# A change to a kernel

A Trainium2 kernel in raw Bass. Each change is traced through the code before it is run; then its result is given, and at the end why.

## The inputs

From the reference program:

~~~python
D_MODEL = 1024
BATCH = 1
SEQ = 2048
DEPTH = 1
D_LRU = D_MODEL // 2
D_CM = D_MODEL - D_LRU
D_MIX = D_LRU + D_CM
LRU_HEADS = 8
LRU_HEAD_DIM = D_LRU // LRU_HEADS
CM_GROUPS = 8
CONV_SHORT = 4
CONV_LONG = 31
LRU_C = 8.0
D_FF = ((8 * D_MODEL + 3 * 256 - 1) // (3 * 256)) * 256
D_IN = 2 * D_LRU + 2 * D_CM
EPS = 1e-6
kernel_name = "hymba_style_rglru_conformer_hybrid"
_drawn_inputs = setup_inputs
def setup_inputs(seed: int = 0) -> dict:
    key = jax.random.key(seed)
    ks = jax.random.split(key, 24)
    f32 = jnp.float32
    def nrm(k, shape, fan_in, scale=1.0):
        return jax.random.normal(k, shape, f32) * (scale * fan_in ** -0.5)
    def gain(k, shape):
        return 1.0 + 0.05 * jax.random.normal(k, shape, f32)
    def bias(k, shape):
        return 0.02 * jax.random.normal(k, shape, f32)
    u = jax.random.uniform(ks[9], (DEPTH, D_LRU), f32, 0.9, 0.999)
    a0 = u ** (1.0 / LRU_C)
    lru_lambda = jnp.log(a0) - jnp.log1p(-a0)
    return {
        "x": jax.random.normal(ks[0], (BATCH, SEQ, D_MODEL), f32),
        "norm_mix": gain(ks[1], (DEPTH, D_MODEL)),
        "w_in": nrm(ks[2], (DEPTH, D_MODEL, D_IN), D_MODEL),
        "conv4_w": nrm(ks[3], (DEPTH, CONV_SHORT, D_LRU), CONV_SHORT),
        "conv4_b": bias(ks[4], (DEPTH, D_LRU)),
        "gate_a_w": nrm(ks[5], (DEPTH, LRU_HEADS, LRU_HEAD_DIM, LRU_HEAD_DIM), LRU_HEAD_DIM),
        "gate_a_b": bias(ks[6], (DEPTH, D_LRU)),
        "gate_x_w": nrm(ks[7], (DEPTH, LRU_HEADS, LRU_HEAD_DIM, LRU_HEAD_DIM), LRU_HEAD_DIM),
        "gate_x_b": bias(ks[8], (DEPTH, D_LRU)),
        "lru_lambda": lru_lambda,
        "dw31_w": nrm(ks[10], (DEPTH, CONV_LONG, D_CM), CONV_LONG),
        "dw31_b": bias(ks[11], (DEPTH, D_CM)),
        "cm_ln_g": gain(ks[12], (DEPTH, D_CM)),
        "cm_ln_b": bias(ks[13], (DEPTH, D_CM)),
        "out_norm_lru": gain(ks[14], (DEPTH, D_LRU)),
        "out_norm_cm": gain(ks[15], (DEPTH, D_CM)),
        "w_out": nrm(ks[16], (DEPTH, D_MIX, D_MODEL), D_MIX, 0.5),
        "norm_ffn": gain(ks[17], (DEPTH, D_MODEL)),
        "w_gate": nrm(ks[18], (DEPTH, D_MODEL, D_FF), D_MODEL),
        "w_up": nrm(ks[19], (DEPTH, D_MODEL, D_FF), D_MODEL),
        "w_down": nrm(ks[20], (DEPTH, D_FF, D_MODEL), D_FF, 0.5),
        "norm_final": gain(ks[21], (D_MODEL,)),
    }
def setup_inputs(seed=0):
    import zlib
    import numpy as np
    out = dict(_drawn_inputs(seed))
    spreads = {}
    factors = {'gate_a_b': 8.0,
     'gate_x_b': 8.0,
     'dw31_b': 4.316,
     'cm_ln_g': 2.988,
     'cm_ln_b': 8.0,
     'out_norm_lru': 4.092,
     'out_norm_cm': 3.473,
     'norm_ffn': 3.088}
    for name, (base, spread) in spreads.items():
        noise = np.random.default_rng([zlib.crc32(name.encode()), seed]).standard_normal(out[name].shape)
        drawn = base * np.exp(spread * noise) if base else spread * noise
        out[name] = __import__('jax').numpy.asarray(drawn.astype(out[name].dtype))
    for name, factor in factors.items():
        out[name] = (out[name] * factor).astype(out[name].dtype)
    return out
~~~

## The kernel

This version passes the check below. Parts that the changes do not touch are left out, as marked.

~~~python
from contextlib import ExitStack
import concourse.bass as bass
from concourse import mybir
ALU = mybir.AluOpType
ACT = mybir.ActivationFunctionType
F32 = mybir.dt.float32
F32R = mybir.dt.float32r
BF16 = mybir.dt.bfloat16
P = 128
TILE = 512
KIB = 1024
EPS = 1e-6
LRU_C = 8.0
SCRATCH = 1024
def hybrid_block(nc, x, norm_mix, w_in, conv4_w, conv4_b, gate_a_w, gate_a_b, gate_x_w, gate_x_b,
                 lru_lambda, dw31_w, dw31_b, cm_ln_g, cm_ln_b, out_norm_lru, out_norm_cm,
                 w_out, norm_ffn, w_gate, w_up, w_down, norm_final, out):
    S, D = x.shape[1], x.shape[2]
    CH = conv4_b.shape[1]
    NJ = CH // P
    KD = D // P
    KH = KD // 2
    F = w_gate.shape[2]
    TAPS4, TAPS31 = conv4_w.shape[1], dw31_w.shape[1]
    HALF = 2 * TILE
    NH = S // HALF
    NS = HALF // TILE
    NT = S // P
    TPH = HALF // P
    UNITS = NH * NJ
    PPAIRS = 2 * UNITS
# ... lines 32 to 37 stand in the diff
    outr = out.rearrange("a (t p) d -> (a t) p d", p=P)
    w_in_r = w_in.rearrange("a (k p) n -> p (a k) n", p=P)
# ... lines 40 to 43 left out
    R_DW, R_DWB = 0, TAPS31
    R_C4 = R_DWB + 1
    R_C4B = R_C4 + TAPS4
    R_BA, R_BX, R_LAM, R_LNG, R_LNB, R_ONL, R_ONC = range(R_C4B + 1, R_C4B + 8)
# ... lines 48 to 54 stand in the diff
    with ExitStack() as ctx:
        base = (nc.sbuf_base + 63) // 64 * 64
        def at(name, shape, dt, offset):
            return nc.alloc_sbuf_tensor_at(name, shape, dt, offset=base + offset)
        def sem(name):
            return ctx.enter_context(nc.semaphore(name))
        h_hi = at("h_hi", [P, KD, HALF], F32R, 0)
        h_lo = at("h_lo", [P, KD, HALF], F32R, 32 * KIB)
        wo_hi = at("wo_hi", [P, KD, D], F32R, 0)
        wo_lo = at("wo_lo", [P, KD, D], F32R, 32 * KIB)
        a_lo = [at(f"a_lo{n}", [P, KH, TILE], F32R, (64 + 8 * n) * KIB) for n in range(7)]
        a_raw = [at(f"a_raw{n}", [P, KH, TILE], F32, (64 + 8 * n) * KIB) for n in range(7)]
# ... lines 67 to 77 left out
        quad = at("quad", [P, 4, TILE], F32, 136 * KIB)
# ... lines 79 to 86 left out
        x2 = [at(f"x2_{t}", [P, D], F32, o * KIB) for t, o in enumerate(x2_at)]
        gfin = at("gfin", [P, D], F32, 200 * KIB)
        junk2 = at("junk2", [P, D], BF16, 214 * KIB)
        w_hi = [at(f"w_hi{s}", [P, 2, KD, P], F32R, (64 + 16 * s) * KIB) for s in range(2)]
        w_lo = [at(f"w_lo{s}", [P, 2, KD, P], F32R, (72 + 16 * s) * KIB) for s in range(2)]
# ... lines 92 to 94 left out
        c_lo = at("c_lo", [P, HALF], F32R, 116 * KIB)
        prod = [at(f"prod{n}", [P, HALF], F32, o * KIB) for n, o in enumerate((180, 112))]
# ... lines 97 to 103 stand in the diff
        sg = at("sg", [P, HALF], F32, 156 * KIB)
        dst = [at(f"dst{s}", [P, HALF], F32, (160 + 4 * s) * KIB) for s in range(2)]
        y_raw = [at(f"y_raw{n}", [P, KD, P], F32, o * KIB) for n, o in enumerate((90, 112, 144, 148, 156, 160))]
        y_hi = [at(f"y_hi{n}", [P, KD, P], F32R, int(o * KIB)) for n, o in enumerate((104, 120, 152, 160, 188.125, 128))]
        y_lo = [at(f"y_lo{n}", [P, KD, P], F32R, o * KIB) for n, o in enumerate((96, 124, 156, 164, 180, 132))]
        xt = [at(f"xt{s}", [P, D], F32, o * KIB) for s, o in enumerate((168, 172, 176, 160, 164, 200, 208, 212))]
# ... lines 110 to 113 left out
        row = [at(f"row{n}", [P, D], F32, (168 + 4 * n) * KIB) for n in range(4)]
# ... lines 115 to 120 left out
        hn = [at(f"hn{s}", [P, D], F32, (208 + 4 * s) * KIB) for s in range(2)]
# ... lines 122 to 128 left out
        ident = small("ident", P)
# ... lines 130 to 155 left out
        SPP = len(CHUNKS)
# ... lines 157 to 175 left out
        ps = [ctx.enter_context(nc.psum_tensor(f"ps{b}", [P, TILE], F32)) for b in range(4)]
        acc = ctx.enter_context(nc.psum_tensor("acc", [P, HALF], F32))
        ps += [acc[:, 0:TILE], acc[:, TILE:HALF]]
        ps += [ctx.enter_context(nc.psum_tensor(f"ps{b}", [P, TILE], F32)) for b in (6, 7)]
        ps = [b[:, :] for b in ps]
# ... lines 181 to 200 left out
        s_wlo = sem("w_lo_ready")
# ... lines 202 to 231 left out
        s_nstd = sem("ln_std")
# ... lines 233 to 238 left out
        s_rsty = sem("rms_lru_read")
# ... lines 240 to 244 left out
        s_ylo = sem("y_lo_ready")
# ... lines 246 to 256 stand in the diff
        s_ald = [sem(f"a_loaded{n}") for n in range(7)]
# ... lines 258 to 273 left out
        s_qld = sem("quad_loaded")
# ... lines 275 to 288 left out
        FIRST_APART = 1
# ... lines 290 to 301 left out
        DIRECT = (0, TPH // 2, TPH // 2 + 1)
        TURNED = {3: (0, 1), 4: (2, 3)}
# ... lines 304 to 324 left out
        def aux_x(g):
            return g if g < TPH else g + NS * (NJ - 1)
        def aux_g(u, st):
            return (TPH if u < NJ - 1 else NT) + NS * u + st
# ... lines 329 to 332 left out
        def yb(w):
            return 4 + w if w < 2 else (w + 1) % 2 if w < TPH else 2 + w % 2
        def from_sbuf(w):
# ... lines 336 to 341 stand in the diff
        def w_loaded(q):
            return s_w[q % 2], 32 * (q // 2 + 1) + (16 if q % 2 else -16)
        def turn_bank(g, b):
            return ps[6 + b] if g >= TPH or g % 2 == 0 else ps[2 + b] if g < TPH // 2 else ps[4 + b]
        def w_out_loaded(n):
            q = PPAIRS + n
# ... lines 348 to 353 left out
        def _(sp_):
# ... lines 355 to 357 left out
            def load_pair(q):
                u, which = divmod(q, 2)
                j = u % NJ
                if q >= 2:
                    sp_.wait_ge(s_wlo, FIRST_APART + q - 1)
# ... lines 363 to 383 left out
            sp_.dma_start(g_row[:, :], norm_mix.broadcast_to([P, D])).then_inc(s_gmix, 16)
            rows = [(dw31_w[0], R_DW, TAPS31), (dw31_b, R_DWB, 1), (conv4_w[0], R_C4, TAPS4), (conv4_b, R_C4B, 1),
# ... lines 386 to 410 left out
            def load_w_out(n):
                if n < 2:
                    sp_.wait_ge(s_wlo, FIRST_APART + PPAIRS + n - 1)
# ... lines 414 to 421 left out
            def load_y(w):
# ... lines 423 to 425 left out
                if w in DIRECT:
                    for half in (slice(0, NJ // 2), slice(NJ // 2, NJ)):
                        sp_.dma_start(y_raw[yb(w)][:, half], y_scr[half, :, cols].rearrange("j p s -> p j s")
# ... lines 429 to 431 left out
                sp_.dma_start(y_raw[yb(w)][:, NJ:KD], d_scr[:, :, cols].rearrange("j p s -> p j s")).then_inc(s_yl[w % 2], 16)
# ... lines 433 to 436 left out
            def store_x2(w):
                sp_.wait_ge(s_hn, w + 1)
# ... lines 439 to 449 stand in the diff
                lo, hi = (slice(0, KH), slice(KH, KD))
                if i is None:
# ... lines 452 to 454 left out
                for n, (k, c) in enumerate(((hi, 0), (lo, 0), (hi, 1), (lo, 1))):
                    sp_.dma_start(m_raw[b][:, n], source[:, k, cols[c]]).then_inc(s_mraw[b], 16)
            load_raw(2)
            load_raw(3)
            for u in range(UNITS):
# ... lines 460 to 467 left out
                elif u == UNITS - 1:
# ... lines 469 to 471 left out
                    sp_.wait_ge(s_pair[3], PPAIRS - 1)
# ... lines 473 to 495 left out
            sp_.wait_ge(s_wlo, FIRST_APART + PPAIRS + 3)
            sp_.dma_start(g_row[:, :], norm_ffn.broadcast_to([P, D])).then_inc(s_gmix, 16)
# ... lines 498 to 509 left out
            for w in range(NT):
# ... lines 511 to 522 left out
                if w == 4:
                    sp_.wait_ge(s_ylo, max(DIRECT) + 1)
# ... lines 525 to 529 left out
                for turned in TURNED.get(w, (w - 1,) if 5 <= w < NT - 1 else ()):
                    store_h2(turned)
# ... lines 532 to 543 stand in the diff
            load_matrix(1)
            for w in (NT - 2, NT - 1):
                sp_.wait_ge(s_outf[2], w + 1)
                sp_.wait_ge(s_outf[3], w + 1)
                sp_.dma_start(x2_scr[w], row[w % 4][:, :]).then_inc(s_x2st[w % 2], 16)
# ... lines 549 to 556 stand in the diff
                    sp_.dma_start(hs_scr[n, :, k], quad[:, source]).then_inc(s_qst, 16)
            def store_operand(m, h, i, at_step):
                step = FI * h + at_step
                source, done = {3: (gt[h][:, 0, 0:TILE], (s_fm, 3 * step + 1)), 4: (gt[h][:, 1, TILE:HALF], (s_fm, 3 * step + 3)),
# ... lines 561 to 563 left out
                sp_.wait_ge(*done)
                sp_.dma_start(f_scr[m, i, :, h].rearrange("a p s -> (a p) s") if not isinstance(i, int)
                              else f_scr[m, i, :, h], source).then_inc(s_fst[m - 1], 16)
# ... lines 567 to 574 left out
                    load_matrix(b, i + 1) if not isinstance(i, int) else load_matrix(2 * (i + 1) + b)
            for h in range(NH):
# ... lines 577 to 584 stand in the diff
                        k = QUADS.index(i)
                        if k:
# ... lines 587 to 596 left out
                if h + 1 < NH:
                    next_matrices(h, FI - 1, FI - 1)
# ... lines 599 to 607 stand in the diff
            def load_step(j):
                p, k = STEPS[j]
                m, (c0, c1) = DOWN_ORDER[p], CHUNKS[k]
                if p == 0 or k == 0:
                    sp_.wait_ge(s_fst[m - 1], 16 * (NH * FI - (j < 3)))
                if j >= 2:
                    sp_.wait_ge(s_dlo, 2 * (j - 1))
                sp_.dma_start(f_raw[j % 2][:, 0:c1 - c0].rearrange("p c (h s) -> p c h s", h=NH),
                              f_scr[m, c0:c1].rearrange("c p h s -> p c h s")).then_inc(s_dld[j % 2], 16)
                for n, (r, dh) in enumerate(WD[m][:2]):
# ... lines 618 to 633 left out
            sp_.wait_ge(s_f21, NH * FI)
# ... lines 635 to 650 left out
            sp_.dma_start(outr[row_tile(NB - 1, 0)][:, TILE:D], last_row[:, TILE:D]).then_inc(s_ost, 16)
# ... lines 652 to 655 left out
        def _(pool):
            g = nc.gpsimd
            g.memset(ident[:, :], 0.0).then_inc(s_init, 1)
# ... lines 659 to 669 left out
            def split_lo(q):
                pool.wait_ge(s_whi, FIRST_APART + q + 1)
                g.tensor_tensor(w_lo[q % 2][:, :, :, :], w_raw[q % 2][:, :, :, :], f32(w_hi[q % 2][:, :, :, :]),
                                ALU.subtract).then_inc(s_wlo, 1)
# ... lines 674 to 676 left out
            for e in range(2):
# ... lines 678 to 680 left out
                g.tensor_tensor(w_lo[0][:, e], w_raw[0][:, e], f32(w_hi[0][:, e]), ALU.subtract).then_inc(s_wlo, 1)
# ... lines 682 to 722 left out
            def fold(m, what):
                into = ny[m] if what == "lru" else nsq[m]
                source = nd[m] if what == "mean" else into
                pool.wait_ge(*{"mean": (s_nld[m], 32), "lru": (s_sqy, m + 1), "var": (s_sq, m + 1),
                               "cm": (s_sq2, m + 1)}[what])
                g.tensor_tensor(into[:, 0:2], source[:, 0:2], source[:, 2:4], ALU.add).then_inc(s_fold, 1)
# ... lines 729 to 740 left out
            for u in range(UNITS):
# ... lines 742 to 754 left out
                if u == UNITS - 1:
                    pool.wait_ge(s_conv4, UNITS)
                    y_lo_part(0)
                    pool.wait_ge(s_wlo, FIRST_APART + PPAIRS + WOQ)
# ... lines 759 to 811 left out
            def hidden(m, i, n, h):
                c, st, source, what = ((0, 0, y2s, "11"), (1, 0, u2s, "12"), (1, 1, p5s, "22"))[n]
                tile = gt[h][:, c, st * TILE:(st + 1) * TILE]
                pool.wait_ge(s_c, summed_quarter(m, what))
# ... lines 816 to 822 stand in the diff
                        continue
                    if waits:
                        pool.wait_ge(s_qs, 4 * k + waits)
                    g.tensor_tensor(quad[:, into], quad[:, x1], quad[:, x2_], op).then_inc(s_qs, 1)
            def gate_block(m, i, first=False, k=None, behind=None):
                if behind is None:
# ... lines 829 to 832 left out
                if k is not None:
# ... lines 834 to 881 left out
            pool.wait_ge(s_fsd, 2 * NH * FI)
# ... lines 883 to 888 left out
        def _(act):
# ... lines 890 to 895 left out
            def split_hi(q):
# ... lines 897 to 899 left out
                a.copy(w_hi[q % 2][:, :, :, :], w_raw[q % 2][:, :, :, :]).then_inc(s_whi, 1)
            def x_std(g):
                act.wait_ge(*x_loaded(g))
                step(a.activation(junk[:, :], xt[xb(g)][:, :], ACT.Square, accum_out=ssq[:, g:g + 1]))
                a.activation(rstd[:, g:g + 1], ssq[:, g:g + 1], ACT.Sqrt, bias=eps[:, 0:1], scale=1.0 / D).then_inc(s_std, 1)
            def x_hi(g):
                i = g % TPH
                for b in range(2):
                    act.wait_ge(s_aux_done[b], aux_x(g) + 1)
                    if g == TPH and b == 0:
                        act.wait_ge(s_pair[1], PPAIRS // NH)
                    if g == TPH + TPH // 2 and b == 0:
                        act.wait_ge(s_pair[3], PPAIRS // NH)
# ... lines 913 to 920 left out
            def norm_std(m, bank):
                act.wait_ge(s_var, m + 1)
                a.activation(nrs[m][:, :], ps[bank], ACT.Sqrt, bias=eps[:, 0:1]).then_inc(s_nstd, 1)
            def norm_rms_lru(m, bank):
                act.wait_ge(s_rm2, m + 1)
                a.activation(rms[:, 8 * m:8 * m + 8:2], ps[bank][:, 0:4], ACT.Sqrt, bias=eps[:, 0:1]).then_inc(s_rsty, 1)
# ... lines 927 to 941 stand in the diff
                s = u % 2
                cols = slice(st * TILE, (st + 1) * TILE)
                done = 2 * u + (1 if first else 2)
                act.wait_ge(s_pair[2 * st], done)
                if first:
# ... lines 947 to 949 left out
                    a.copy(glu[s][:, PAD31 + st * TILE:PAD31 + (st + 1) * TILE], ps[2 * st]).then_inc(s_free[2 * st], 1)
                else:
                    if st == 0 and u >= 1:
                        act.wait_ge(s_prod, (TAPS4 - 1) * u)
                    a.copy(xl[:, PAD4 + st * TILE:PAD4 + (st + 1) * TILE], ps[2 * st]).then_inc(s_free[2 * st], 1)
# ... lines 955 to 967 left out
                act.wait_ge(s_pair[2 * st + 1], done)
                if first:
                    if u >= 1:
                        act.wait_ge(s_glu, (NS + 1) * (u - 1) + st + 1)
                    a.activation(sg[:, cols], ps[2 * st + 1], ACT.Sigmoid).then_inc(s_free[2 * st + 1], 1)
                else:
                    if st == 0 and u >= 2:
                        act.wait_ge(s_yst[s], 16 * (u // 2))
                    a.activation(gel[s][:, cols], ps[2 * st + 1], ACT.Gelu_apprx_tanh).then_inc(s_free[2 * st + 1], 1)
# ... lines 977 to 1001 left out
            def gates(u, tiles=range(NS)):
                j = u % NJ
                for st in tiles:
# ... lines 1005 to 1008 left out
                    a.activation(decay_of(u)[:, cols], ps[6], ACT.Sigmoid, bias=col(j, R_BA)).then_inc(s_rr, 1)
# ... lines 1010 to 1012 left out
                    a.activation(ib[:, cols], ps[7], ACT.Sigmoid, bias=col(j, R_BX)).then_inc(s_ir, 1)
# ... lines 1014 to 1031 left out
            def w_out_hi(n):
                act.wait_ge(*w_out_loaded(n))
                if n == 0:
                    act.wait_ge(s_pair[3], PPAIRS)
# ... lines 1036 to 1039 left out
            def c_split(u):
# ... lines 1041 to 1043 left out
                a.copy(c_hi[:, :], cv[u % 2][:, :]).then_inc(s_chi, 1)
            def y_split(w):
# ... lines 1046 to 1048 left out
                elif w == 1:
                    act.wait_ge(s_wlo, FIRST_APART + PPAIRS + 1)
# ... lines 1051 to 1054 left out
                if w in DIRECT:
# ... lines 1056 to 1058 left out
                    a.copy(y_hi[yb(w)][:, NJ:KD], late).then_inc(s_yhi, 1)
                else:
                    a.copy(y_hi[yb(w)][:, :, :], y_raw[yb(w)][:, :, :]).then_inc(s_yhi, 1)
# ... lines 1062 to 1080 left out
            a.copy(gw_hi[:, :, :, :], gw_raw[:, :, :, :]).then_inc(s_gws, 1)
# ... lines 1082 to 1131 left out
            y_split(2)
            gate_functions(UNITS - 1)
# ... lines 1134 to 1148 stand in the diff
                a.activation(rstd[:, w:w + 1], ssq[:, w:w + 1], ACT.Sqrt, bias=eps[:, 0:1], scale=1.0 / D
                             ).then_inc(s_std2, 1)
            def a_high(n):
                a.copy(a_hi[n][:, :, :], a_raw[n][:, :, :]).then_inc(s_ahi, 1)
            def raw_hi(m, b, count):
                act.wait_ge(s_mraw[b], 64 * count)
                a.copy(b_hi[b][:, :, :, :], m_raw[b][:, 0:3]).then_inc(s_mhi, 1)
            def sums_hi(m, b):
                act.wait_ge(s_t, 4 * m + 4)
                a.copy(t_hi[b][:, :, :, :], t_sum[b][:, :, :, :]).then_inc(s_mhi, 1)
            row_std(0)
            root(UNITS - 1)
            norm_rms_lru(1, 7)
            norm_std(1, 6)
# ... lines 1163 to 1170 stand in the diff
                    norm_rms_cm(1, 5)
# ... lines 1172 to 1180 stand in the diff
                        if m == 2:
                            norm_rms_lru(m, 4)
                    if w - first == 3:
                        norm_swish(m)
                    if w - first == 4:
                        norm_rms_cm(m, 5)
                if w == NT - 1:
                    act.wait_ge(s_sum0, 4)
                    act.wait_ge(s_out[1], NT)
                    a_high(2)
# ... lines 1191 to 1204 stand in the diff
            act.wait_ge(s_out[3], NT)
            BANK_Y, BANK_Z, BANK_X = ps[4], ps[0], (ps[5], ps[1])
# ... lines 1207 to 1216 left out
            def copy_y(m, i, b, first=False):
# ... lines 1218 to 1222 left out
                a.copy(y2s[:, :], BANK_Y).then_inc(s_copy, 1)
            def copy_p5(m, i, b, first=False):
# ... lines 1225 to 1227 left out
                elif not first:
                    act.wait_ge(s_fm, 3 * i)
                a.copy(p5s[:, :], BANK_Z).then_inc(s_copy, 1)
            def copy_u2(m, i, b, first=False):
# ... lines 1232 to 1234 left out
                elif not first:
# ... lines 1236 to 1242 stand in the diff
                    act.wait_ge(s_pr[6], m)
# ... lines 1244 to 1249 left out
                if starts is None:
# ... lines 1251 to 1265 stand in the diff
            def up_block(m, i, h, first=False, ends=None):
# ... lines 1267 to 1286 left out
            def chunks_hi(j, f_free=None, wd_free=None):
# ... lines 1288 to 1291 left out
                a.copy(f_hi[j % 3][:, 0:n], f_raw[j % 2][:, 0:n]).then_inc(s_dhi, 1)
# ... lines 1293 to 1296 left out
                a.copy(wd_hi[j % 3][:, 0:n], wd_raw[j % 2][:, 0, 0:n]).then_inc(s_dhi, 1)
# ... lines 1298 to 1325 left out
            a.activation(rms[:, 0:1], ssq[:, 0:1], ACT.Identity, bias=eps[:, 0:1], scale=1.0 / D).then_inc(s_std2, 1)
# ... lines 1327 to 1333 left out
            a.activation(last_row[:, TILE:D], last_row[:, TILE:D], ACT.Copy, scale=rstd[:, NT - 1:NT]).then_inc(s_std2, 1)
        @block.vector
        def _(dve):
# ... lines 1337 to 1359 left out
            def parameters():
                dve.wait_ge(s_part, 2)
                v.tensor_copy(par[:, :], ps[3][:, 0:NJ * NR]).then_inc(s_parc, 1)
# ... lines 1363 to 1416 left out
            def norm_inverse(m):
                dve.wait_ge(s_nstd, m + 1)
# ... lines 1419 to 1442 left out
            def w_out_lo(n):
                dve.wait_ge(s_whi, FIRST_APART + PPAIRS + n + 1)
# ... lines 1445 to 1449 left out
                ins.then_inc(s_wlo, 1)
# ... lines 1451 to 1516 left out
            def conv31(u):
# ... lines 1518 to 1521 left out
                done = {}
# ... lines 1523 to 1529 left out
                for n in range(EVENS):
# ... lines 1531 to 1539 left out
                    dve.wait_ge(s_dve, done["even"])
                    counted("even", v.scalar_tensor_tensor(out=even, in0=t[:, k:k + HALF:2], scalar=col(j, R_DW + k),
                                                           in1=even, op0=ALU.mult, op1=ALU.add))
                    if k + 1 < TAPS31:
                        dve.wait_ge(s_dve, done["odd"])
# ... lines 1545 to 1551 left out
                dve.wait_ge(s_dve, done["even"])
                v.scalar_tensor_tensor(out=d[:, 2:HALF:2], in0=even[:, 1:TILE], scalar=bias, in1=d[:, 1:HALF - 1:2],
                                       op0=ALU.add, op1=ALU.add)
                counted("first", v.scalar_tensor_tensor(out=d[:, 0:1], in0=even[:, 0:1], scalar=bias,
                                                        in1=odd_halo[:, j:j + 1], op0=ALU.add, op1=ALU.add))
                dve.wait_ge(s_dve, done["first"])
# ... lines 1558 to 1562 left out
                for n in range(EVENS // 2):
                    beside(u, EVENS + 1 + n)
                    k = 2 * n
                    dve.wait_ge(s_dve, done["even" if n else "both"])
# ... lines 1567 to 1570 left out
                    else:
                        dve.wait_ge(s_dve, done["odd"])
# ... lines 1573 to 1576 left out
                dve.wait_ge(s_dve, done["odd"])
# ... lines 1578 to 1583 left out
            def a_low(h, n):
                dve.wait_ge(s_ahi, 7 * h + n + 1)
                v.tensor_tensor(a_lo[n][:, :, :], a_raw[n][:, :, :], f32(a_hi[n][:, :, :]), ALU.subtract
                                ).then_inc(s_alo_dve, 1)
            def first_half_sum(n):
# ... lines 1589 to 1595 stand in the diff
                                ).then_inc(s_sum0, 1)
            def weight_sum(m, b, n, loaded=None):
# ... lines 1598 to 1610 left out
            def row_scaled(w):
                dve.wait_ge(s_std2, w + 1)
                step(v.reciprocal(rstd[:, w:w + 1], rstd[:, w:w + 1]))
                if w == 0:
                    dve.wait_ge(s_gmix, 48)
# ... lines 1616 to 1624 stand in the diff
                        norm_centre(m, 4)
                    if w - first == 2:
                        norm_scale(m)
            for w in range(NT):
# ... lines 1629 to 1631 left out
                elif w > 2:
                    add_row(w, first_weight_sums if w == NT - 1 else lambda: norm_between(w))
# ... lines 1634 to 1642 stand in the diff
                if w in SUM_AT:
                    for n in range(2):
                        first_half_sum(2 * SUM_AT.index(w) + n)
            BANK_X = (ps[5], ps[1])
# ... lines 1647 to 1656 left out
            def sum12(m, i, b, h, first=False):
# ... lines 1658 to 1661 left out
                v.tensor_tensor(u2s[:, :] if b else gt[h][:, 1, 0:TILE], u2s[:, :], ps[0], ALU.add).then_inc(s_c, 1)
# ... lines 1663 to 1694 left out
            def matrix_block(m, i, b, h, first=False, count=None, last=False, early=(), late=(), second=False):
                if first and not b:
# ... lines 1697 to 1701 left out
                    dve.wait_ge(s_hn, NT)
# ... lines 1703 to 1706 left out
                else:
# ... lines 1708 to 1719 left out
                    if not b:
                        f_sum(2, i - 1, h, second)
# ... lines 1722 to 1727 stand in the diff
                    f_sum(0, i, h, first and h == 0)
# ... lines 1729 to 1802 left out
            v.tensor_tensor(last_row[:, TILE:D], last_row[:, TILE:D], gfin[:, TILE:D], ALU.mult).then_inc(s_fsq, 1)
# ... lines 1804 to 1813 left out
        def _(pe):
            def product(bank, lhs, rhs, chunks, start=True, stop=True, before=None, more=False):
                for n, c in enumerate(chunks):
# ... lines 1817 to 1821 left out
                    mm = pe.matmul(bank, lhs[1](c), rhs[0](c), start=False, stop=last, skip_group_check=more)
                return mm
            def pair(whi, wlo, hhi, hlo, used, tile_ready=None, turn=None):
                for st in range(NS):
# ... lines 1826 to 1828 left out
                    for e in range(2):
                        if used is not None:
                            pe.wait_ge(s_free[2 * st + e], used)
                        product(ps[2 * st + e],
                                (lambda k: whi[:, e, k], lambda k: wlo[:, e, k]),
                                (lambda k: hhi[:, k, cols], lambda k: hlo[:, k, cols]),
                                range(KD), before=turn and (lambda k: turn(st, e, k))).then_inc(s_pair[2 * st + e], 1)
            def turn_x(g):
                pe.wait_ge(s_xn, g + 1)
                for b in range(2):
# ... lines 1839 to 1842 left out
                    for k in range(4):
                        c = (4 * b + k) * P
                        mm = pe.transpose(turn_bank(g, b)[:, k * P:(k + 1) * P], xt[xb(g)][:, c:c + P], ident[:, :])
                    mm.then_inc(s_aux_done[b], 1)
            def free_aux(b, use):
                turned = sum(aux_x(g) < use for g in range(NT))
                gates = sum(aux_g(u, st) < use for u in range(UNITS) for st in range(NS))
                if turned:
                    pe.wait_ge(s_hlo, 2 * (turned - 1) + b + 1)
# ... lines 1852 to 1861 left out
            def norm_rows(m, what, bank, done):
                tile, chunks = summed(m, what)
                for j in range(chunks):
                    mm = pe.matmul(ps[bank], mean_w[:, :], tile[:, j], start=j == 0, stop=j == chunks - 1)
                mm.then_inc(done, 1)
            def norm_columns(m, what, bank, done):
                tile, chunks = summed(m, what)
                for t in range(TILE // P):
                    for j in range(chunks):
                        mm = pe.matmul(ps[bank][:, t:t + 1], tile[:, j, t * P:(t + 1) * P], mean_w[:, 0:1],
                                       start=j == 0, stop=j == chunks - 1)
                mm.then_inc(done, 1)
# ... lines 1874 to 1886 left out
            for b in range(2):
                mm = pe.matmul(ps[4 + b], ones[0:1, :], g_line[:, b * TILE:(b + 1) * TILE], start=True, stop=True)
            mm.then_inc(s_part, 1)
# ... lines 1890 to 1893 left out
            def turn_parameters():
                pe.wait_ge(s_par, 16 * 11)
                for j in range(NJ):
                    mm = pe.transpose(ps[3][:, j * NR:(j + 1) * NR], par_rows[0:NR, j * P:(j + 1) * P], ident[0:NR, 0:NR])
                mm.then_inc(s_part, 1)
            def project(q):
                h, r = divmod(q, 2 * NJ)
                pe.wait_ge(s_wlo, q + 1 if q == 0 else FIRST_APART + q + 1)
                def tiles(st):
                    pe.wait_ge(s_hlo, 2 * (h * TPH + (st + 1) * TILE // P) - (q == st == 0))
                    if q == 0 and st == 1:
                        pe.wait_ge(s_parc, 1)
                def turn(st, e, k):
# ... lines 1907 to 1916 left out
                    if q == 0 and (st, e, k) == (0, 0, KH):
                        pe.wait_ge(s_hlo, TPH)
                    if q == 0 and (st, e, k) == (0, 1, 0):
                        pe.wait_ge(s_wlo, FIRST_APART + 1)
# ... lines 1921 to 1928 left out
            def gates_ready(u):
# ... lines 1930 to 1934 left out
                if u == N0 + 1:
                    pe.wait_ge(s_rsty, 1)
                    pe.wait_ge(s_nstd, 1)
# ... lines 1938 to 1955 left out
            pe.wait_ge(s_free[3], PPAIRS)
# ... lines 1957 to 1973 stand in the diff
                if w == 4:
                    pe.wait_ge(s_conv31, UNITS)
                    norm_sums_cm(1, 5)
                for m, first in NORM_STEP.items():
                    if w - first == 4:
                        pe.wait_ge(s_nstd, m + 1)
                        norm_sums_cm(m, 5)
            def norm_steps(w):
                for m, first in NORM_STEP.items():
                    if w - first == 1:
                        pe.wait_ge(*((s_conv31, UNITS) if m == 2 else (s_rsty, m)))
# ... lines 1985 to 1994 left out
            for w in range(NT):
                b = yb(w)
                pe.wait_ge(s_ylo, w + 1)
                for group in range(2):
                    if group:
                        norm_sums(w)
                    if w == 0:
                        pe.wait_ge(s_wlo, FIRST_APART + PPAIRS + WOQ // 2 * (group + 1))
                    for dh in range(2):
# ... lines 2004 to 2009 left out
                        elif e == 3:
                            gates_tile(UNITS - 1, 1)
                            pe.wait_ge(s_dc, 2)
                        product(ps[e],
# ... lines 2014 to 2016 left out
                if w == 1:
                    free_aux(1, AUX_USES)
# ... lines 2019 to 2026 stand in the diff
                    if (new_half, n) in A_LO_POOL:
# ... lines 2028 to 2034 left out
                elif n == 1:
# ... lines 2036 to 2047 left out
                product(BANKS[b][n], (lambda k: whi[b][:, c, k], lambda k: wlo[b][:, c, k]),
                        (lambda k: a_hi[n][:, k], lambda k: a_lo[n][:, k]), range(KH), start=n < 3, more=n >= 3
                        ).then_inc(s_pr[n], 1)
            def two_matrices(m, i, new_half=None, first=False, last=False, next_half=None, between=None):
                for b in range(2):
                    for n in range(1, 6):
                        if between and not b:
                            between(n)
                        matrix_product(n, m + b, i, b, None if b else new_half, first)
                    if b == 0:
                        matrix_product(0, m + 1, i, 1, None, first)
                    elif not last:
# ... lines 2060 to 2067 stand in the diff
            pe.wait_ge(s_rsty, 4)
            pe.wait_ge(s_rsts, 4)
            matrix_product(0, 0, 0, 0, 0, first=True)
            two_matrices(0, 0, new_half=0, first=True, between=last_rows)
            for h in range(NH):
# ... lines 2073 to 2076 left out
                two_matrices(MH * (h + 1) - 2, FI * (h + 1) - 1, last=h + 1 == NH, next_half=None if h else 1)
            DOWN = (2, 3, 6, 7, 4, 5, 0, 1)
            def down_product(j, e, first, last):
                c0, c1 = step_chunks(j)
                s, rows = j % 3, slice(e * P, (e + 1) * P)
# ... lines 2082 to 2084 left out
            def down_step(j):
                p, k = STEPS[j]
                pe.wait_ge(s_dlo, 2 * j + 2)
                for e in range(NB):
                    if j == 0 and e == 4:
                        pe.wait_ge(s_f21, NH * FI)
                    if p and k == 0:
                        pe.wait_ge(s_downf, NB * (p - 1) + e + 1)
                    mm = down_product(j, e, k == 0, k == SPP - 1)
                    if k == SPP - 1:
                        mm.then_inc(s_down, 1)
                if k < SPP - 1:
                    mm.then_inc(s_down, 1)
# ... lines 2098 to 2102 left out
            for e in range(NB):
                mm = down_product(last - 1, e, False, False)
                if e == 0:
                    mm.then_inc(s_down, 1)
# ... lines 2107 to 2125 left out
~~~

## The check

Each version is built for the chip and then run in the instruction-level simulator with its race detector on. The run must end, and the outputs must be finite and agree with the reference within bounds. A version can fail by a data race, a semaphore race, a deadlock, NaN or inf, wrong values, a read of memory that it has not written, or a refusal by the build. The simulator fills memory that was never written with NaN and refuses most reads of bytes that still belong to an earlier tile.

## Change 1, to the kernel above

~~~diff
--- before.py
+++ after.py
@@ -32,6 +32,8 @@
     FI = F // P // 2
     WOQ = KD // 2
     HD = gate_a_w.shape[2]
+    SQ = 32
+    SQS = P // SQ
     PAD4, PAD31 = TAPS4 - 1, TAPS31 - 1
     assert D == 2 * CH == 1024 and F % (2 * P) == 0 and S == NH * HALF and NH == 2
     xr = x.rearrange("a (t p) d -> (a t) p d", p=P)
@@ -48,7 +50,7 @@
     NR = R_ONC + 1
     d_scr = nc.dram_tensor("d_scr", [NJ, P, S], F32).ap()
     y_scr = nc.dram_tensor("y_scr", [NJ, P, S], F32).ap()
-    h2_scr = nc.dram_tensor("h2_scr", [NH, P, KD, HALF], F32).ap()
+    h2_scr = nc.dram_tensor("h2_scr", [NH, SQ, KD, SQS, HALF], F32).ap()
     hs_scr = nc.dram_tensor("hs_scr", [4, P, KD // 2, TILE], F32).ap()
     f_scr = nc.dram_tensor("f_scr", [8, FI, P, NH, TILE], F32).ap()
     x2_scr = nc.dram_tensor("x2_scr", [NT, P, D], F32).ap()
@@ -97,7 +99,7 @@
         gw_hi = at("gw_hi", [P, NJ, 2, P], F32R, 120 * KIB)
         gw_lo = at("gw_lo", [P, NJ, 2, P], F32R, 124 * KIB)
         w_raw = [at(f"w_raw{s}", [P, 2, KD, P], F32, o * KIB) for s, o in enumerate((128, 136, 200, 208))]
-        h2t = [at(f"h2t{s}", [P, KD, P], F32, (136 + 4 * s) * KIB) for s in range(2)]
+        h2t = [at(f"h2t{s}", [P, D // SQ, SQ], F32, o * KIB) for s, o in enumerate((136, 140, 184, 188))]
         uw = [at(f"uw{n}", [P, HALF], F32, o * KIB) for n, o in enumerate((144, 184))]
         su = at("su", [P, HALF], F32, 148 * KIB)
         ib = at("ib", [P, HALF], F32, 152 * KIB)
@@ -246,11 +248,10 @@
         s_out = [sem(f"out_bank_done{b}") for b in range(4)]
         s_outf = [sem(f"out_bank_read{b}") for b in range(4)]
         s_xr = [sem(f"residual_loaded{n}") for n in range(4)]
-        s_tr = [sem(f"turned{b}") for b in range(2)]
         s_std2 = sem("std2_ready")
         s_hn = sem("hn_ready")
-        s_h2c = sem("h2_copied")
-        s_h2st = [sem(f"h2_stored{n}") for n in range(2)]
+        s_turned = sem("hn_squares_turned")
+        s_h2st = [sem(f"h2_stored{n}") for n in range(4)]
         s_x2st = [sem(f"x2_stored{n}") for n in range(2)]
         s_a0 = sem("first_half_loaded")
         s_sum0 = sem("first_half_sums")
@@ -336,6 +337,10 @@
             m = w // (TILE // P)
             first = w % (TILE // P)
             return m, nd[m][:, :, first * P:(first + 1) * P]
+        def hb(w):
+            return w % 4 if w < TPH else w % 2
+        def h2_stores(n, rows):
+            return 16 * SQS * sum(hb(w) == n for w in range(rows))
         def decay_of(u):
             return uw[u // (UNITS - 1)]
         AUX_USES = NT + NS * UNITS
@@ -439,11 +444,15 @@
                 sp_.dma_start(x2_scr[w], row[w % 4][:, :]).then_inc(s_x2st[w % 2], 16)
             def store_h2(w):
                 h, i = divmod(w, TPH)
-                sp_.wait_ge(s_h2c, 2 * (w + 1))
-                sp_.dma_start(h2_scr[h, :, :, i * P:(i + 1) * P], h2t[w % 2][:, :, :]).then_inc(s_h2st[w % 2], 16)
-            def quarter(h, a):
+                sp_.wait_ge(s_turned, w + 1)
+                for t in range(SQS):
+                    sp_.dma_start(h2_scr[h, :, :, :, i * P + t * SQ:i * P + (t + 1) * SQ].rearrange("j k q s -> j (k q) s"),
+                                  h2t[hb(w)][t * SQ:(t + 1) * SQ]).then_inc(s_h2st[hb(w)], 16)
+            def load_quarter(n, h, a, done):
                 half, st = {"A11": (0, 0), "A12": (1, 0), "A21": (0, 1), "A22": (1, 1)}[a]
-                return h2_scr[h, :, half * KH:(half + 1) * KH, st * TILE:(st + 1) * TILE]
+                for q in range(SQS):
+                    sp_.dma_start(a_raw[n][q * SQ:(q + 1) * SQ],
+                                  h2_scr[h, :, half * KH:(half + 1) * KH, q, st * TILE:(st + 1) * TILE]).then_inc(done, 16)
             def load_matrix(m, i=None):
                 b = m % 2
                 source = (w_gate_r, w_up_r)[b]
@@ -532,12 +541,12 @@
                 if 2 <= w < NT - 2:
                     load_residual(w + 2)
                 if w == LOAD_AT:
-                    for n in range(2):
-                        sp_.wait_ge(s_h2st[n], 16 * TPH // 2)
+                    for n in range(4):
+                        sp_.wait_ge(s_h2st[n], h2_stores(n, TPH))
                     sp_.wait_ge(s_out[3], TPH)
                 if LOAD_AT <= w < LOAD_AT + 2:
                     for n, a in (((6, "A22"), (5, "A21")), ((1, "A11"), (0, "A12")))[w - LOAD_AT]:
-                        sp_.dma_start(a_raw[n][:, :, :], quarter(0, a)).then_inc(s_a0, 16)
+                        load_quarter(n, 0, a, s_a0)
                 if w == LOAD_AT + 2:
                     load_matrix(0)
             sp_.wait_ge(s_out[3], NT)
@@ -549,8 +558,11 @@
             for w in (NT - 2, NT - 1):
                 store_h2(w)
             def load_quad(k):
-                for n, a in enumerate(("A11", "A12", "A21", "A22")):
-                    sp_.dma_start(quad[:, n], quarter(1, a)[:, k]).then_inc(s_qld, 16)
+                for n, (half, st) in enumerate(((0, 0), (1, 0), (0, 1), (1, 1))):
+                    for q in range(SQS):
+                        sp_.dma_start(quad[q * SQ:(q + 1) * SQ, n],
+                                      h2_scr[1, :, half * KH + k, q, st * TILE:(st + 1) * TILE]
+                                      ).then_inc(s_qld, 16)
             def store_quad(k):
                 sp_.wait_ge(s_qs, 4 * (k + 1))
                 for n, source in enumerate((3, 0, 1, 2)):
@@ -577,8 +589,8 @@
                 for i in range(QUADS[-1] + 2 if h == 0 else 0):
                     next_matrices(h, i, i)
                     if i == QUADS[0]:
-                        for n in range(2):
-                            sp_.wait_ge(s_h2st[n], 16 * NT // 2)
+                        for n in range(4):
+                            sp_.wait_ge(s_h2st[n], h2_stores(n, NT))
                     if i - 1 in QUADS:
                         store_quad(QUADS.index(i - 1))
                     if i in QUADS:
@@ -599,9 +611,11 @@
                     sp_.wait_ge(s_qst, 64 * len(QUADS))
                     for n in range(7):
                         sp_.wait_ge(s_pr[n], MH)
-                        source = {0: quarter(1, "A12"), 1: quarter(1, "A11"), 6: quarter(1, "A22")}.get(n)
-                        sp_.dma_start(a_raw[n][:, :, :], hs_scr[n - 2] if source is None else source
-                                      ).then_inc(s_ald[n], 16)
+                        source = {0: "A12", 1: "A11", 6: "A22"}.get(n)
+                        if source is None:
+                            sp_.dma_start(a_raw[n][:, :, :], hs_scr[n - 2]).then_inc(s_ald[n], 16)
+                        else:
+                            load_quarter(n, 1, source, s_ald[n])
                         if n == 4:
                             store_operand(3, h, FI - 1, FI - 1)
                     store_f(h, FI - 1, FI - 1, (4,))
@@ -816,7 +830,7 @@
                 pool.wait_ge(s_silu, 4 * i + n + 1)
                 g.tensor_tensor(tile, tile, source[:, :], ALU.mult).then_inc(s_fm, 1)
             def quad_sums(k, part):
-                pool.wait_ge(s_qld, 64 * (k + 1))
+                pool.wait_ge(s_qld, 64 * SQS * (k + 1))
                 for n, (into, x1, op, x2_, waits) in enumerate(((3, 2, ALU.add, 3, 0), (2, 0, ALU.subtract, 2, 1),
                                                                 (0, 3, ALU.subtract, 0, 2), (1, 1, ALU.subtract, 0, 3))):
                     if n // 2 != part:
@@ -927,15 +941,13 @@
             def norm_rms_cm(m, bank):
                 act.wait_ge(s_rm1, m + 1)
                 a.activation(rms[:, 8 * m + 1:8 * m + 8:2], ps[bank][:, 0:4], ACT.Sqrt, bias=eps[:, 0:1]).then_inc(s_rsts, 1)
-            def norm_swish(m, between=None, turned=None):
+            def norm_swish(m, between=None):
                 act.wait_ge(s_dn, m + 1)
                 for j in range(NJ):
                     a.activation(nd[m][:, j], nd[m][:, j], ACT.Silu, scale=col(j, R_LNG), bias=col(j, R_LNB)
                                  ).then_inc(s_ysw, 1)
                 if between is not None:
                     y_split(between)
-                if turned is not None:
-                    h2_copy(turned)
                 act.wait_ge(s_ysw, NJ * (m + 1))
                 a.activation(nsq[m][:, :, :], nd[m][:, :, :], ACT.Square).then_inc(s_sq2, 1)
             def evacuate(u, st, first, between=()):
@@ -1134,15 +1146,6 @@
             squares_cm(1)
             two_minus(UNITS - 1)
             y_split(3)
-            def h2_copy(w):
-                if w == 0:
-                    act.wait_ge(s_wlo, FIRST_APART + PPAIRS + WOQ)
-                elif w >= 2:
-                    act.wait_ge(s_h2st[w % 2], 16 * (w // 2))
-                for b in range(2):
-                    act.wait_ge(s_tr[b], w + 1)
-                    a.copy(h2t[w % 2][:, 4 * b:4 * b + 4], ps[6 + b].rearrange("p (k s) -> p k s", k=4)
-                           ).then_inc(s_h2c, 1)
             def row_std(w):
                 act.wait_ge(s_outf[3], w + 1)
                 step(a.activation(junk[:, :], row[w % 4][:, :], ACT.Square, accum_out=ssq[:, w:w + 1]))
@@ -1163,8 +1166,7 @@
             for w in range(NT):
                 if w == 1:
                     row_std(1)
-                    norm_swish(1, between=DIRECT[1], turned=0)
-                    h2_copy(1)
+                    norm_swish(1, between=DIRECT[1])
                 if 4 <= w < NT - 1:
                     y_split(w + 1)
                 if w == 4:
@@ -1172,9 +1174,6 @@
                 for m, first in NORM_STEP.items():
                     if w - first == 1:
                         squares_lru(m)
-                        if w == 4:
-                            h2_copy(2)
-                            h2_copy(3)
                         squares_cm(m)
                     if w - first == 2:
                         norm_std(m, 5)
@@ -1191,14 +1190,12 @@
                     sums_hi(0, 0)
                     a_high(3)
                     row_std(w)
-                if 5 <= w < NT - 1:
-                    h2_copy(w - 1)
                 if 1 < w < NT - 1:
                     row_std(w)
                 if w - NORM_STEP[3] == 3:
                     norm_rms_lru(3, 4)
                 if w == LOAD_AT + 3:
-                    act.wait_ge(s_a0, 64)
+                    act.wait_ge(s_a0, 64 * SQS)
                     a_high(0)
                     a_high(1)
                     raw_hi(0, 0, 1)
@@ -1236,7 +1233,7 @@
                     act.wait_ge(s_fm, 3 * i - 1)
                 a.copy(u2s[:, :], BANK_X[b]).then_inc(s_copy, 1)
             def second_a_high(n):
-                act.wait_ge(s_ald[n], 16)
+                act.wait_ge(s_ald[n], 16 * (SQS if n in (0, 1, 6) else 1))
                 a_high(n)
             def gate_block(m, i, h, first=False, starts=None):
                 if not first:
@@ -1251,15 +1248,12 @@
                     raw_hi(m + 1, 1, i + 1)
                 copy_p5(m, i, 0, first)
                 if starts == 0:
-                    h2_copy(NT - 2)
                     a_high(6)
                 silu(i, 0, h)
                 copy_u2(m, i, 0, first)
                 if starts == 1:
                     second_a_high(6)
                 sums_hi(m + 1, 1)
-                if starts == 0:
-                    h2_copy(NT - 1)
                 silu(i, 1, h)
                 silu(i, 2, h)
                 copy_y(m + 1, i, 1)
@@ -1589,7 +1583,7 @@
                 into, x1, op, x2_ = ((2, 5, ALU.add, 6), (5, 1, ALU.subtract, 5), (3, 2, ALU.subtract, 1),
                                      (4, 0, ALU.subtract, 3))[n]
                 if n == 0:
-                    dve.wait_ge(s_a0, 64)
+                    dve.wait_ge(s_a0, 64 * SQS)
                 else:
                     dve.wait_ge(s_sum0, n)
                 v.tensor_tensor(a_raw[into][:, :, :], a_raw[x1][:, :, :], a_raw[x2_][:, :, :], op
@@ -1616,9 +1610,14 @@
                     dve.wait_ge(s_rm1, 1)
                     dve.wait_ge(s_wlo, FIRST_APART + PPAIRS + WOQ)
                 if w >= 2:
-                    dve.wait_ge(s_tr[1], w - 1)
+                    dve.wait_ge(s_turned, w - 1)
                 v.scalar_tensor_tensor(out=hn[w % 2][:, :], in0=row[w % 4][:, :], scalar=rstd[:, w:w + 1],
                                        in1=g_row[:, :], op0=ALU.mult, op1=ALU.mult).then_inc(s_hn, 1)
+            def row_turned(w):
+                dve.wait_ge(s_hn, w + 1)
+                if w >= 4:
+                    dve.wait_ge(s_h2st[hb(w)], h2_stores(hb(w), w))
+                v.transpose(h2t[hb(w)].rearrange("p b i -> p (b i)"), hn[w % 2][:, :]).then_inc(s_turned, 1)
             def norm_between(w):
                 for m, first in NORM_STEP.items():
                     if w - first == 1:
@@ -1634,9 +1633,15 @@
                 if w == NT - 1:
                     a_low(0, 3)
                 if w == 3:
+                    row_turned(0)
+                    row_turned(1)
                     row_scaled(2)
                 if w == 1 or 3 <= w < NT - 2:
                     row_scaled(w)
+                if w == 3:
+                    row_turned(2)
+                if 3 <= w < NT - 2:
+                    row_turned(w)
                 for m, first in NORM_STEP.items():
                     if w - first == 4:
                         norm_rms(m)
@@ -1722,6 +1727,9 @@
                         f_sum2(i - 1, h, second)
                 sum12(m, i, b, h, first)
                 sum22(m, i, b, h, first)
+                if first and not b:
+                    row_turned(NT - 2)
+                    row_turned(NT - 1)
                 for n in late:
                     a_low(1, n)
                 if b and not late:
@@ -1957,17 +1965,6 @@
             norm_mean(1, 3)
             gates_ready(UNITS - 1)
             gates_tile(UNITS - 1, 0)
-            def turn_h2(w):
-                pe.wait_ge(s_hn, w + 1)
-                for b in range(2):
-                    if w:
-                        pe.wait_ge(s_h2c, 2 * (w - 1) + b + 1)
-                    else:
-                        pe.wait_ge(s_nstd if b == 0 else s_rsty, 2)
-                    for k in range(4):
-                        c = (4 * b + k) * P
-                        mm = pe.transpose(ps[6 + b][:, k * P:(k + 1) * P], hn[w % 2][:, c:c + P], ident[:, :])
-                    mm.then_inc(s_tr[b], 1)
             for b in range(4):
                 pe.wait_ge(s_free[b], PPAIRS)
             def norm_sums(w):
@@ -2019,8 +2016,6 @@
                     norm_sums_lru(1, 7)
                     free_aux(0, AUX_USES)
                     norm_var(1, 6)
-                for turned in TURNED.get(w, (w - 1,) if 5 <= w < NT - 1 else ()):
-                    turn_h2(turned)
             BANKS = [[ps[4], ps[5], ps[0], ps[5], ps[0], ps[5], ps[5]], [ps[4], ps[1], ps[0], ps[1], ps[0], ps[1], ps[1]]]
             def matrix_product(n, m, i, b, new_half=None, first=False):
                 if new_half is not None:
@@ -2060,8 +2055,6 @@
                         matrix_product(0, m + 2, i + 1, 0, next_half)
                     matrix_product(6, m + b, i, b, None if b else new_half, first)
             def last_rows(n):
-                if n in (4, 5):
-                    turn_h2(NT - 6 + n)
                 if n == 2:
                     for e in range(2):
                         pe.wait_ge(s_outf[e], NT)
~~~

### Trace

1. Hunks in order.
- Constants: SQ=32, SQS=4.
- `h2_scr` becomes [2, 32, 8, 4, 1024].
- `h2t` becomes four [128, 32, 32] F32 tiles at 136, 140, 184 and 188 KiB.
- Semaphores: `s_tr` and `s_h2c` go, `s_turned` arrives, and `s_h2st` grows to four.
- Helpers `hb` and `h2_stores` are added.
- SP: `store_h2` is four DMAs per row tile. `load_quarter` replaces `quarter`. `load_quad`, the second-half reload and the waits on `s_h2st` change.
- Pool: the `s_qld` count is multiplied by SQS.
- ACT: `h2_copy` is removed everywhere, and the `s_a0` and `s_ald` counts change.
- DVE: the `s_a0` count and the `row_scaled` wait change; `row_turned` and its calls are added.
- PE: `turn_h2` and its calls are removed, freeing `ps[6]` and `ps[7]` there.

2. Does the block transpose give the right layout? VectorE transposes independent 32×32 blocks, as the Trainium skill's Vector engine page states. So `h2t[32t+j, b, i] = hn[32t+i, 32b+j]`. Feature d = 32b+j = 128k+32q+j gives b = 4k+q. The store views DRAM as "j k q s -> j (k q) s", whose middle index is 4k+q, and the token is i*P + 32t + i'. Partition block t of `h2t` goes to columns `i*P + t*SQ`. Both sides are [32, 32, 32], and k and q merge because k's stride is four times q's. The map is exact.

3. Reading back: `a_raw[n][q*SQ:(q+1)*SQ]` is [32, 4, 512], and `h2_scr[h, :, half*KH:..., q, ...]` is also [32, 4, 512]. Partition 32q+j receives feature 128k+32q+j, the order that the weight layout "(k p)" expects. `load_quad` uses chunk `half * KH + k`. Its pairs (0,0),(1,0),(0,1),(1,1) equal the old A11, A12, A21, A22. Partitions are stepped only through dim 0 on the SBUF side, in separate DMAs, as the skill's DMA page requires.

4. Counts. `s_a0`: 4 quarters × 4 DMAs × 16 = 256 = 64*SQS, at both ACT and DVE. `s_qld`: 4 × 4 × 16 = 256 per k, matching Pool. `s_ald[n]`: 64 for n = 0, 1, 6 and 16 for 2 to 5, and `second_a_high` distinguishes the same set. `s_h2st`, per row: 64. Slot 0 holds rows 0, 4, 8, 10, 12, 14, so `h2_stores(0, NT)` = 384. Slot 2 holds rows 2 and 6, giving 128. All are sums of full increments.

5. Can another row's increments fill a wait early? At LOAD_AT, SP waits for slot 0 at 128 while row 8's store may already be issued. That store needs `s_turned` ≥ 9, and `row_turned(8)` first waits `s_h2st[0]` ≥ `h2_stores(0, 8)` = 128. Row 4's wait is 64, row 10's is 192 and row 14's is 320, so only one row per slot is ever in flight. Its four DMAs are consumed only as a full 64. No partial fill is possible.

6. `hn` reuse. `row_scaled(w)` waits `s_turned` ≥ w-1, so tile w-2 has been transposed. At w=3 the DVE order is turned 0, turned 1, scaled 2 (needs 1), scaled 3 (needs 2), turned 2, turned 3. At w=8: scaled 8 needs 7, then turned 8. The loop ends at 13. Rows 14 and 15 need 13 and 14, both reached. `row_turned` has `dve.wait_ge(s_hn, w + 1)`, so the same-engine read after write is guarded by a semaphore, which the Vector engine page demands.

7. Deadlock, first trips. SP at w=3 stores rows 0 and 1, needing `s_turned` 2. DVE reaches that at w=3 with no wait on `s_h2st`, because `if w >= 4` skips it. Row 4 at DVE needs row 0's store, issued by SP at w=3. In the middle, row 10 needs row 8's store, issued by SP at w=9, before any printed wait that needs row 10.

8. Last trip: `row_turned(14)` sits after `sum22` in the first block. It needs 320 on slot 0, whose row 12 was stored at SP w=13. Row 15 needs row 13, stored at w=14. Before storing row 14, SP issues `load_matrix(1)`. PE needs those weights for `matrix_product(0, m + 1, i, 1, ...)` ahead of product 6, but product 5, which comes before both, presumably feeds `sum22`. ACT's copies for b=0 come before its later waits in `gate_block`. So `sum22` needs nothing that SP issues after the row-14 store. No cycle shows.

9. New bytes at 184..192 KiB. `uw[1]` is 184..188 and holds the decay of unit 7. ACT issues `root(UNITS - 1)` before `row_std` of rows 1 and up. `row_turned(2)` follows `row_scaled(2)`, which waits `s_std2` ≥ 3, after that root. `y_hi[4]` is 188.125..192.125, used for w=0 only. `row_turned(3)` follows row 3's sums, and PE matmuls complete in order, so PE has finished tile 0. Slots 2 and 3 are not used from row 8 on, and the LOAD_AT wait covers their stores before `load_matrix(0)`. Tiles whose offsets are in left-out lines cannot be compared.

10. Bytes at 136..144. `w_raw[1]` and `quad` share them. The old ACT wait on `s_wlo` for all of `w_out` is gone. `row_scaled(0)` holds `dve.wait_ge(s_wlo, FIRST_APART + PPAIRS + WOQ)`, and DVE itself writes the tile afterwards. Quad's first load waits for all four `s_h2st` at the totals for NT.

11. Removed PE waits. `turn_h2(0)` waited `s_nstd` and `s_rsty` ≥ 2 before touching banks 6 and 7. With the transposes gone those banks are next used in the down phase, after PE's `pe.wait_ge(s_rsty, 4)` and the `s_nstd` waits of later steps. ACT is FIFO, so its reads of banks 6 and 7 for m=1 are earlier. The removed `h2_copy` ordered nothing else printed: `a_high(6)` still follows `act.wait_ge(s_out[3], NT)`.

12. Operands: the transpose takes one SBUF input and one SBUF output, both [128, 1024] F32 from partition 0, so no quadrant mismatch arises. `h2t[...]` is rearranged on the tensor itself, a form that the printed kernel uses only on access patterns; a small build risk. Most DMAs have runs of 128 B (1024 per store), far below 65,535 descriptors per engine.

13. `hn` rows 14 and 15 now stay live until after `sum22`, where PE formerly read them between products 4 and 5. Which tile next occupies 208..216 KiB, and what guards it, is in left-out lines apart from `junk2` at 214. `junk2` belongs with the final norm, long after `s_turned`. This lifetime remains unsettled.

14. Weighing: layout, counts, slot recycling and progress all close. The riskiest new access is the DVE write of `h2t[2]` over `uw[1]`, closed by `dve.wait_ge(s_std2, w + 1)` in `row_scaled(2)`. The residual risk is a race on the longer-lived `hn` or on the 184..192 KiB bytes. The forecast is a pass.

Verdict before the run: it passes the check (chance of passing: 77 in 100).

### Result

The version passed the check. It also gave the right result on a Trainium2 chip.

## Why change 1 passed

A near version failed with a semaphore race:

~~~text
SemaphoreRace: DVE (I-4935) waits for semaphore $198 h2_stored0 >= 64, which can be met by SP (I-424) (incremented it to 16), SP (I-425) (incremented it to 32), SP (I-426) (incremented it to 48), SP (I-427) (incremented it to 64) and also by SP (I-447) (incremented it to 80), SP (I-448) (incremented it to 96), SP (I-449) (incremented it to 112), SP (I-450) (incremented it to 128): on hardware the wait may pass after either.
~~~

From that version to this one:

~~~diff
--- before.py
+++ after.py
@@ -252,5 +252,5 @@
         s_hn = sem("hn_ready")
         s_turned = sem("hn_squares_turned")
-        s_h2st = [sem(f"h2_stored{n}") for n in range(2)]
+        s_h2st = [sem(f"h2_stored{n}") for n in range(4)]
         s_x2st = [sem(f"x2_stored{n}") for n in range(2)]
         s_a0 = sem("first_half_loaded")
@@ -340,4 +340,6 @@
         def hb(w):
             return w % 4 if w < TPH else w % 2
+        def h2_stores(n, rows):
+            return 16 * SQS * sum(hb(w) == n for w in range(rows))
         def decay_of(u):
             return uw[u // (UNITS - 1)]
@@ -446,5 +448,5 @@
                 for t in range(SQS):
                     sp_.dma_start(h2_scr[h, :, :, :, i * P + t * SQ:i * P + (t + 1) * SQ].rearrange("j k q s -> j (k q) s"),
-                                  h2t[hb(w)][t * SQ:(t + 1) * SQ]).then_inc(s_h2st[w % 2], 16)
+                                  h2t[hb(w)][t * SQ:(t + 1) * SQ]).then_inc(s_h2st[hb(w)], 16)
             def load_quarter(n, h, a, done):
                 half, st = {"A11": (0, 0), "A12": (1, 0), "A21": (0, 1), "A22": (1, 1)}[a]
@@ -540,6 +542,6 @@
                     load_residual(w + 2)
                 if w == LOAD_AT:
-                    for n in range(2):
-                        sp_.wait_ge(s_h2st[n], 16 * SQS * TPH // 2)
+                    for n in range(4):
+                        sp_.wait_ge(s_h2st[n], h2_stores(n, TPH))
                     sp_.wait_ge(s_out[3], TPH)
                 if LOAD_AT <= w < LOAD_AT + 2:
@@ -588,6 +590,6 @@
                     next_matrices(h, i, i)
                     if i == QUADS[0]:
-                        for n in range(2):
-                            sp_.wait_ge(s_h2st[n], 16 * SQS * NT // 2)
+                        for n in range(4):
+                            sp_.wait_ge(s_h2st[n], h2_stores(n, NT))
                     if i - 1 in QUADS:
                         store_quad(QUADS.index(i - 1))
@@ -1614,7 +1616,6 @@
             def row_turned(w):
                 dve.wait_ge(s_hn, w + 1)
-                before = [o for o in range(w) if hb(o) == hb(w)]
-                if before:
-                    dve.wait_ge(s_h2st[w % 2], 16 * SQS * (before[-1] // 2 + 1))
+                if w >= 4:
+                    dve.wait_ge(s_h2st[hb(w)], h2_stores(hb(w), w))
                 v.transpose(h2t[hb(w)].rearrange("p b i -> p (b i)"), hn[w % 2][:, :]).then_inc(s_turned, 1)
             def norm_between(w):
~~~

The easiest place to break is slot reuse of `h2t`. `row_turned(4)` overwrites the slot of row 0 and must know that row 0's four stores have landed. The near version signalled slots 0 and 2 on one semaphore, `s_h2st[w % 2]`. Its wait for row 4 was `16 * SQS * (0 // 2 + 1)` = 64. In the message, I-424 to I-427 bring `h2_stored0` to 64. I-447 to I-450, likely row 2's stores, continue to 128, and nothing orders them after the first four have landed or after the wait. Row 2's increments could therefore meet the wait while row 0's data was still being read.

The message shows that a wait must not be one that increments ordered neither after it nor after the increments it counts can also meet. The DMA page adds that two DMAs in flight on one semaphore can pass a wait early, and asks for one semaphore per in-flight slot.

Here `.then_inc(s_h2st[hb(w)], 16)` gives each slot its own semaphore, and `dve.wait_ge(s_h2st[hb(w)], h2_stores(hb(w), w))` waits for that slot's whole past. Row 4 waits for 64, row 8 for 128, row 10 for 192 and row 14 for 320. Each next store in the slot comes only after `s_turned` from that row, so the increments of two rows never mix. The four DMAs of one row may mix, but only the full 64 is awaited.

The trace in hindsight. The forecast was right, and step 5 decided it: one row per slot in flight, only full multiples of 64 awaited. Its counts recompute correctly.

Step 12 is false in "Most DMAs have runs of 128 B". Only the 64 stores do. The loads from `h2_scr` move 512 × 4 = 2048 B runs: 28 by `load_quarter`, and 16 more for each `load_quad`.

Step 13 is false in "between products 4 and 5". `between(n)` ran before product n, so row 14 was turned before product 4 and row 15 before product 5.

Step 8's "presumably feeds" is a guess. Steps 9, 11 and 13 lean partly on left-out lines. The result settles `rearrange` on the tensor itself, the progress of the last rows, and, in the simulator, the longer life of `hn`. The chip run shows right values only.

To carry over. When a change gives a staging buffer more slots or splits its store into several DMAs, check that each slot in flight has its own completion semaphore, or that the other slots' increments which a wait does not count are ordered after the wait or after the increments it counts, and that every wait equals the full count through the last store it waits for.
